# A change to a kernel

A Trainium2 kernel in raw Bass. Each change is traced through the code before it is run; then its result is given, and at the end why.

## The inputs

From the reference program:

~~~python
D_MODEL = 1024
BATCH = 1
SEQ = 256
DEPTH = 2
CHUNK = 64
N_A_LAYERS = DEPTH // 2
N_B_LAYERS = DEPTH - N_A_LAYERS
GMLP_BLOCK = 128
GMLP_WIDTH = D_MODEL
GMLP_GROUPS = 8
GMLP_GROUP_DIM = GMLP_WIDTH // GMLP_GROUPS
N_HEADS = 16
HEAD_DIM = D_MODEL // N_HEADS
LEFT_CHUNKS = 8
BAND = (LEFT_CHUNKS + 1) * CHUNK
PAD = LEFT_CHUNKS * CHUNK
REL_CLIP = 128
REL_SIZE = 2 * REL_CLIP + 1
D_FF = ((8 * D_MODEL // 3 + 127) // 128) * 128
CONV_WIDTH = 3
EPS = 1e-6
NEG_INF = -1e30
HEAD_DIM_2 = 64
N_HEADS_2 = D_MODEL // HEAD_DIM_2
FOX_HEADS = N_HEADS_2 // 2
SWA_HEADS = N_HEADS_2 - FOX_HEADS
SWA_KV_HEADS = max(1, SWA_HEADS // 4)
SWA_WINDOW = 128
Q_BLOCK = 128
DSA_HEADS = N_HEADS_2
DSA_KV_HEADS = max(1, DSA_HEADS // 4)
IDX_HEADS = 8
IDX_DIM = 64
DSA_TOPK_MAX = 256
D_FF_2 = 2816
N_EXPERTS = 8
TOP_K = 2
D_FF_EXPERT = 1408
ROPE_THETA = 10000.0
NORM_EPS = 1e-6
N_EVEN = (DEPTH + 1) // 2
N_ODD = DEPTH // 2
EVEN_IN = sum(EVEN_SPLITS)
ODD_IN = sum(ODD_SPLITS)
def setup_inputs(seed=0):
    out = dict(first_inputs(seed))
    for name, value in second_inputs(seed + 1).items():
        if name != "x":
            out[name + "_2"] = value
    return out
def setup_inputs(seed=0):
    import zlib
    import numpy as np
    out = dict(_drawn_inputs(seed))
    spreads = {}
    factors = {'a_v_norm_g': 3.639,
     'a_b_s': 3.695,
     'kv_norm_g': 4.077,
     'b_norm_g': 8.0,
     'f_conv_b': 3.828,
     'e_norm_mix_2': 3.711,
     'e_sinks_2': 6.449,
     'o_norm_mix_2': 3.004,
     'o_router_b_2': 20.397,
     'o_norm_ffn_2': 3.457}
    for name, (base, spread) in spreads.items():
        noise = np.random.default_rng([zlib.crc32(name.encode()), seed]).standard_normal(out[name].shape)
        drawn = base * np.exp(spread * noise) if base else spread * noise
        out[name] = __import__('jax').numpy.asarray(drawn.astype(out[name].dtype))
    for name, factor in factors.items():
        out[name] = (out[name] * factor).astype(out[name].dtype)
    return out
~~~

## The kernel

This version passes the check below. Parts that the changes do not touch are left out, as marked.

~~~python
from contextlib import ExitStack
import concourse.bass as bass
from concourse import mybir
F32 = mybir.dt.float32
F32R = mybir.dt.float32r
I32 = mybir.dt.int32
U32 = mybir.dt.uint32
ALU = mybir.AluOpType
ACT = mybir.ActivationFunctionType
AXX = mybir.AxisListType.X
P = 128
D = 1024
S = 256
NT = S // P
KT = D // P
DH = 64
NH = D // DH
FF = 2816
FK = FF // P
FE = 1408
NE = 8
W = 512
SLOT = 2048
RAW = 6
SPL = 6
LEAD = 3
AHEAD = 2
MORE = 3
EXP = 18
# ... lines 30 to 56 left out
C_AB = C_BS + KT
# ... lines 58 to 70 left out
        self.width, self.kind, self.q, self.at, self.qat, self.ada = [], [], [], {}, {}, []
        self.nq = 0
        def add(widths, behind=()):
# ... lines 74 to 118 left out
class Tally:
    def __init__(self):
        self.n, self.per, self.i = {}, {}, None
    def up(self, name, k=1):
        self.n[name] = self.n.get(name, 0) + k
        return self(name)
# ... lines 125 to 127 left out
    def loop(self, i, **per):
        self.i, self.per, self.start = i, per, dict(self.n)
# ... lines 130 to 135 left out
def build_program(nc, x_in, cols_in, rows_in, c_in, vg_in, fg1_in, fg_in, pos_in, ws_in, toep_in, rw_in, stream_in, out):
    PL = Plan()
    AT, QAT = PL.at, PL.qat
    ctx = ExitStack()
    with ctx:
        def sb(name, shape, dt=F32):
            return ctx.enter_context(nc.sbuf_tensor(name, shape, dt))
        sems = {}
        def sem(name):
            if name not in sems:
                sems[name] = ctx.enter_context(nc.semaphore(name))
            return sems[name]
        def low(q):
            return wlo[:, PL.s_of[q] % RAW, :]
        with nc.sbuf_tensor("ahi", [P, FK, S], F32R) as ahi, nc.sbuf_tensor("alo", [P, FK, S], F32R) as alo:
            pass
        af = sb("attn_scratch", [P, FK * S])[:, :]
        lf = sb("head_scratch", [P, FK * S])[:, :]
        h = sb("h", [P, NT, D])
        xhi = sb("xhi", [P, KT, S], F32R)
        xlo = sb("xlo", [P, KT, S], F32R)
        with nc.sbuf_tensor("wlo", [P, RAW, SLOT], F32R) as wlo:
            pass
        raw = sb("raw", [P, RAW, SLOT])
        whi = sb("whi", [P, SPL, SLOT], F32R)
        gates = sb("gates", [P, 2, D])
        ident = sb("ident", [P, P])
        ones = sb("ones", [P, P])
# ... lines 164 to 169 left out
        scl2 = sb("scl", [P, 2, 2, KT])
        shf2 = sb("shf", [P, 2, 2, KT])
        gcol = sb("gcol", [P, 2, 2, KT])
        c_row = sb("c_row", [P, D])
        st = sb("st", [P, 64])
        cosT = sb("cosT", [P, NT, DH // 2])
        sinT = sb("sinT", [P, NT, DH // 2])
        posi = sb("posi", [P, NT], I32)
        ps = ctx.enter_context(nc.psum_tensor("ps", [P, 8, 512], F32))
# ... lines 179 to 187 stand in the diff
        g2 = sb("g2", [P, NT, 4])
# ... lines 189 to 194 stand in the diff
        to = tok[:, 0:NT * O_IN].rearrange("p (t d) -> p t d", t=NT)
        xT_c = tok[:, 2 * NT * D:3 * NT * D].rearrange("p (k s) -> p k s", k=KT)
        ab = tok[:, 2048:3072].rearrange("p (t c) -> p t c", t=NT)
        conv = tok[:, 3072:4096].rearrange("p (f s) -> p f s", f=4)
        sg = tok[:, 4096:4608].rearrange("p (f s) -> p f s", f=2)
        bias = af[:, 0:NH * S].rearrange("p (h k) -> p h k", h=NH)
# ... lines 201 to 226 left out
        gt = af[:, 3968:4480].rearrange("p (t k) -> p t k", t=NT)
        eq = af[:, 4480:4992].rearrange("p (t k) -> p t k", t=NT)
        dsab = score
        rws = af[:, 0:KT * NE].rearrange("p (k e) -> p k e", k=KT)
# ... lines 231 to 243 stand in the diff
        def pair(n, w=W):
            return ps[:, 2 * n:2 * n + 2, 0:w]
        def trb(b):
            return ps[:, 6 + b, :].rearrange("p (k s) -> p k s", k=2)
        block = ctx.enter_context(nc.Block())
# ... lines 249 to 265 left out
            eng.wait_ge(sem("lo_done"), PL.s_of[q] + 1 if i is None else i * per + (PL.s_of[q] + 1))
        @block.sync
        def _(sp):
            for t in range(NT):
                sp.dma_start(h[:, t, :], x_in[0, t * P:(t + 1) * P, :]).then_inc(sem(f"x_landed{t}"), 16)
            def load(s, i=None, src=None):
                if s >= RAW:
                    if PL.kind[s - RAW] == "a":
                        sp.wait_ge(sem("lo_done"), s - RAW + 1)
                    else:
                        done = PL.q[s - RAW] + 1
                        sp.wait_ge(sem("w_used"), done if i is None else i * EXP + done)
                w = PL.width[s]
                src = s if src is None else src
                at = stream_in[src, :, 0:w] if i is None else stream_in[bass.ds(i * EXP + src, 1), :, 0:w].rearrange("o p n -> p (o n)")
# ... lines 281 to 294 left out
            sp.wait_ge(sem("counted"), 1)
            most = sp.value_load(count[0:1, NE:NE + 1])
            with sp.If(most > P):
                with sp.Fori(0, NE) as i:
# ... lines 299 to 302 left out
                    with sp.Else():
                        step = 16 * (EXP // RAW)
                        for s in range(AT["more"], AT["more"] + RAW):
                            sp.wait_ge(sem(f"landed{s % RAW}"), i * step + 16 * (s // RAW))
                            sp.sem_inc(sem(f"landed{s % RAW}"), step)
# ... lines 308 to 313 left out
        @block.gpsimd
        def _(g):
            g.memset(ident[:, :], 0.0).then_inc(sem("pool"), 1)
# ... lines 317 to 323 stand in the diff
            g.affine_select(out=tri[:, :], in_=ones[:, :], compare_op=ALU.is_ge, fill=0.0, base=0,
                            pattern=[[1, P]], channel_multiplier=-1).then_inc(sem("consts"), 1)
            g.affine_select(out=causal[:, P:S], in_=causal[:, P:S], compare_op=ALU.is_ge, fill=NEG, base=0,
                            pattern=[[-1, P]], channel_multiplier=1).then_inc(sem("consts"), 1)
            g.affine_select(out=window[:, P:S], in_=window[:, P:S], compare_op=ALU.is_ge, fill=NEG, base=0,
                            pattern=[[-1, P]], channel_multiplier=1).then_inc(sem("consts"), 1)
            g.affine_select(out=window[:, 0:P], in_=window[:, 0:P], compare_op=ALU.is_gt, fill=NEG, base=0,
                            pattern=[[1, P]], channel_multiplier=-1).then_inc(sem("consts"), 1)
            g.dma_start(rw[:, :, :], rw_in.rearrange("(k p) e -> p k e", p=P)).then_inc(sem("rw_landed"), 16)
            g.wait_ge(sem("h_added"), 4)
            g.dma_start(bias, toep_in).then_inc(sem("toep_landed"), 16)
# ... lines 335 to 340 stand in the diff
            T = Tally()
            pos = [0]
            late_x = [False]
            def mm3(o, xh, xl, wh, wl, start, stop):
                pe.matmul(o, xh, wh, start=start, stop=False)
                pe.matmul(o, xh, wl, start=False, stop=False)
                return pe.matmul(o, xl, wh, start=False, stop=stop)
            chunk_n = [0]
            def product(width, kt, xh, xl, at_slot=None, early=False, mid=None, after=None, parts=None):
# ... lines 350 to 355 left out
                for j, n in enumerate(parts):
# ... lines 357 to 363 left out
                    for t in range(NT):
                        for k in range(n):
                            kk = k0 + k
                            last = mm3(ps[:, 2 * pr_ + t, 0:width], xh[:, kk, t * P:(t + 1) * P], xl[:, kk, t * P:(t + 1) * P],
# ... lines 368 to 372 left out
                    last.then_inc(sem("w_used"), 1)
# ... lines 374 to 393 left out
            def tail(src, wait=None):
                pe.wait_ge(sem("tr_free"), T("tr"))
                for t in range(NT):
                    if t and wait:
                        wait()
                    for k in range(4):
                        last = pe.transpose(trb(k // 2)[:, k % 2, t * P:(t + 1) * P], src[:, t, k * P:(k + 1) * P], ident[:, :])
# ... lines 401 to 403 left out
                for r in range(2):
                    pe.wait_ge(sem("tr_free"), T("tr", 1))
                    for t in range(NT):
                        for k in range(2):
                            kk = 4 + 2 * r + k
                            last = pe.transpose(trb(r)[:, k, t * P:(t + 1) * P], src[:, t, kk * P:(kk + 1) * P], ident[:, :])
                    last.then_inc(sem("tr"), 1)
                    T.up("tr")
            def rounds(srcs, first=0):
                for r in range(0, len(srcs), 2):
# ... lines 414 to 416 left out
                    for k in range(r, min(r + 2, len(srcs))):
                        for t in range(NT):
                            src = srcs[k](t)
                            last = pe.transpose(trb(n % 2)[0:src.shape[1], k - r, t * P:(t + 1) * P], src, ident[:, :])
                    last.then_inc(sem("tr"), 1)
                    T.up("tr")
            def normed_product(src, after=None):
# ... lines 424 to 448 left out
                for t in range(NT):
                    for j in range(2):
# ... lines 451 to 456 left out
                        for k in range(4):
# ... lines 458 to 460 left out
                            kk = 4 * j + k
                            last = mm3(ps[:, 2 * pr_ + t, :], xhi[:, kk, t * P:(t + 1) * P], xlo[:, kk, t * P:(t + 1) * P],
                                       wh[:, k, :], wl[:, k, :], kk == 0, kk == KT - 1)
                        if t:
                            last.then_inc(sem("w_used"), 1)
# ... lines 466 to 474 left out
            def transposes(n, i=None):
                pe.wait_ge(sem("tok_ready"), T.up("tok_ready"))
                pe.wait_ge(sem("tr_free"), T("tr"))
                for f in range(n):
                    for t in range(NT):
                        last = pe.transpose(ps[:, 6 + f // 2, (f % 2) * S + t * P:(f % 2) * S + (t + 1) * P],
# ... lines 481 to 736 left out
            def keep_on(n):
                for _ in range(n):
                    pe.matmul(ps[:, 2 * (chunk_n[0] % 2), 0:S], tri[:, :], causal[:, :], start=True, stop=True)
# ... lines 740 to 750 left out
            keep_on(4)
            pe.wait_ge(sem("member"), 1)
            pe.matmul(ps[:, 4, 32:32 + NE], tri[:, :], member[:, 0, :], start=True, stop=True)
# ... lines 754 to 778 stand in the diff
                T.up("x_gt")
            def scatter(gated=False):
                T.up("x_y")
                if not gated:
                    pe.wait_ge(sem("y_copied"), T("x_y"))
                for n in range(2):
                    if gated:
                        pe.wait_ge(sem("yg_split"), T.up("x_ys"))
# ... lines 787 to 790 left out
                    m.then_inc(sem("y_psum"), 1)
            def hidden(j, i):
                w = W if j < 5 else 256
                if j == 3:
                    pe.wait_ge(sem("gt_copied"), T("x_gt"))
                for hf in range(2):
                    s = pos[0]
                    pos[0] += 1
                    if j == 0:
                        pe.wait_ge(sem("xg_ready"), T.up("x_s"))
                    wait_lo(pe, s, i, EXP)
                    wh = whi[:, s % SPL, 0:4 * w].rearrange("p (k n) -> p k n", k=4)
                    wl = low(s)[:, 0:4 * w].rearrange("p (k n) -> p k n", k=4)
                    for k in range(4):
                        kk = 4 * hf + k
                        m = mm3(ps[:, (2, 0, 1)[j % 3], 0:w], xhi[:, kk, 0:P], xlo[:, kk, 0:P], wh[:, k, :], wl[:, k, :],
                                kk == 0, kk == KT - 1)
                    m.then_inc(sem("w_used"), 1)
            def turn(j):
                pe.wait_ge(sem("x_tok"), T.up("x_acc") + 1)
                pe.wait_ge(sem("x_tr_free"), T("x_tr", -1))
                for f in range(2 if j < 5 else 1):
# ... lines 813 to 824 stand in the diff
                    pos[0] += 1
                    pe.wait_ge(sem("x_a"), T.up("x_a"))
                    wait_lo(pe, s, i, EXP)
# ... lines 828 to 834 stand in the diff
                hidden(0, i)
                if not first:
                    scatter()
                hidden(1, i)
                turn(0)
                turn_places()
# ... lines 841 to 857 stand in the diff
            expert(0, last=True)
            for _ in range(6):
                pe.matmul(ps[:, 2, 0:P], tri[:, :], ones[:, :], start=True, stop=True)
            scatter(gated=True)
            pe.wait_ge(sem("counted"), 1)
# ... lines 863 to 874 stand in the diff
                                turn(j - 1)
                            if j == 1:
                                turn_places()
                        out_of(i)
# ... lines 879 to 885 stand in the diff
        def _(act):
            T = Tally()
            act.dma_start(posi[:, :], pos_in).then_inc(sem("rows_landed"), 16)
            act.dma_start(rows[:, :], rows_in.to_broadcast([P, R_END])).then_inc(sem("rows_landed"), 16)
# ... lines 890 to 893 left out
            def split(n, i=None, per=0):
                while pos[0] < min(n, top[0]):
                    q = pos[0]
                    pos[0] += 1
                    s = PL.s_of[q]
                    w = PL.width[s]
                    act.wait_ge(sem(f"landed{s % RAW}"), 16 * (s // RAW + 1) if i is None else i * (16 * (EXP // RAW)) + 16 * (s // RAW + 1))
                    if q >= SPL:
                        act.wait_ge(sem("w_used"), q - SPL + 1 if i is None else i * per + (q - SPL + 1))
                    act.activation(whi[:, q % SPL, 0:w], raw[:, s % RAW, 0:w], ACT.Copy).then_inc(sem("hi_done"), 1)
# ... lines 904 to 939 left out
                act.wait_ge(sem("w_used"), used[0])
# ... lines 941 to 974 left out
            def residual_normed(kt, layer, part, gained=False):
# ... lines 976 to 995 left out
                for t in range(NT):
# ... lines 997 to 1004 left out
                    for k in range(4, KT):
                        m = act.activation(xT_c[:, k, t * P:(t + 1) * P], ps[:, 7, (k - 4) * P:(k - 3) * P], ACT.Identity,
                                           scale=scl2[:, layer, part, k:k + 1], bias=shf2[:, layer, part, k:k + 1])
                    m.then_inc(sem("tr_free"), 1)
            def conv_ffn(layer):
# ... lines 1010 to 1017 left out
                def convolve(j, between=lambda: None):
                    act.wait_ge(sem("tr"), T.up("tr"))
                    act.wait_ge(sem("conv_used"), T("conv_used"))
                    for f in range(4):
                        c = (f % 2) + (f // 2) * FK + 2 * j
                        sc, bi = cols[:, cw + 4 * FK + c:cw + 4 * FK + c + 1], cols[:, cb + c:cb + c + 1]
                        m = act.activation(conv[:, f, :], ps[:, 6 + f // 2, (f % 2) * S:(f % 2 + 1) * S], ACT.Identity,
                                           scale=sc, bias=bi)
# ... lines 1026 to 1234 left out
            for t in range(NT):
# ... lines 1236 to 1238 left out
                act.activation(xT_c[:, 4:KT, t * P:(t + 1) * P], ps[:, 6 + t, :].rearrange("p (k s) -> p k s", k=4), ACT.Copy)\
                    .then_inc(sem("tr_free"), 1)
            act.wait_ge(sem("ms"), T.up("ms"))
            act.activation(st[:, 4:6], st[:, 2:4], ACT.Sqrt).then_inc(sem("rms"), 1)
# ... lines 1243 to 1263 stand in the diff
                split(used[0] + MORE, i, EXP)
                act.wait_ge(sem("w_used"), i * EXP + used[0])
                act.wait_ge(sem("x_tok"), T("x_sg", -1))
                act.activation(sgx[:, 0:m], ps[:, (2, 0, 1)[j % 3], m:2 * m], ACT.Silu).then_inc(sem("x_silu"), 1)
                T.up("x_sg")
            def places():
                act.wait_ge(sem("gt_psum"), T.up("x_gt"))
                act.activation(GT, ps[:, 2, 0:S].rearrange("p (t i) -> p t i", t=NT), ACT.Copy).then_inc(sem("gt_copied"), 1)
# ... lines 1272 to 1278 stand in the diff
                split(used[0] + MORE, i, EXP)
                if not first:
                    act.wait_ge(sem("y_psum"), T.up("x_y", 2))
                if gated:
                    for n in range(2):
                        act.wait_ge(sem("yg"), T.up("x_yg"))
                        act.activation(yhi[:, 4 * n:4 * n + 4, :], yg[:, n * W:(n + 1) * W].rearrange("p (k c) -> p k c", c=P), ACT.Copy)\
                            .then_inc(sem("yg_hi"), 1)
# ... lines 1287 to 1294 stand in the diff
                act.activation(st[:, 30:31], ones[:, 0:1], ACT.Silu)
                for j in range(6):
                    silu(j, i)
                    if j > 0:
                        hi_of(j - 1)
# ... lines 1300 to 1315 stand in the diff
            used[0] += EXP * (NE - 3)
# ... lines 1317 to 1332 stand in the diff
                                hi_of(j - 1)
                            if j == 1:
                                places()
                        split(used[0] + 4, i, EXP)
                        hi_of(5)
# ... lines 1338 to 1344 stand in the diff
            for n in range(2):
                for t in range(NT):
# ... lines 1347 to 1352 left out
            for n in range(2):
                c = slice(n * W, (n + 1) * W)
                act.activation(TA[:, 0, c], macc[:, 0, c], ACT.Copy, scale=st[:, 6:7]).then_inc(sem("out_first"), 1)
        @block.vector
        def _(dve):
# ... lines 1358 to 1360 left out
            def link(ins):
                ins.then_inc(sem("dve"), 1)
                dve.wait_ge(sem("dve"), T.up("dve"))
            top = [QAT["end"]]
            seen = [0]
            def split(n, i=None, per=0):
                while pos[0] < min(n, top[0]):
                    q = pos[0]
                    pos[0] += 1
                    s = PL.s_of[q]
                    w = PL.width[s]
                    dve.wait_ge(sem("hi_done"), q + 1 if i is None else i * per + (q + 1))
                    dve.tensor_tensor(low(q)[:, 0:w], raw[:, s % RAW, 0:w], whi[:, q % SPL, 0:w].bitcast(F32),
                                      ALU.subtract).then_inc(sem("lo_done"), 1)
                    if s + 1 < len(PL.kind) and PL.kind[s + 1] == "a":
                        modulate(s + 1)
            def modulate(s):
                at, layer, n = PL.ada[seen[0]]
# ... lines 1379 to 1383 left out
                for b in range(2):
# ... lines 1385 to 1387 left out
                    at = C_AB + layer * 6 * KT + blk
                    m = dve.tensor_tensor_reduce(wk, wk, c_row[:, :], 1.0, cols[:, at:at + 1], ALU.mult, ALU.add,
                                                 (shf2, scl2, gcol)[kind][:, layer, part, k:k + 1])
                m.then_inc(sem("lo_done"), 1)
                if seen[0] % ADA == 0:
                    dve.wait_ge(sem("lo_done"), s + 1)
                    for part in range(2):
                        at = (C_GEM, C_GEF, C_GOM, C_GOF)[2 * layer + part]
# ... lines 1396 to 1402 left out
                    dve.wait_ge(sem("w_used"), used[0])
# ... lines 1404 to 1424 left out
                        dve.wait_ge(sem("w_used"), used[0] - 1 + r // 2)
# ... lines 1426 to 1461 left out
                        dve.wait_ge(sem("w_used"), used[0])
# ... lines 1463 to 1466 left out
            def residual_normed(kt, gate, layer, part, gained=False):
# ... lines 1468 to 1499 left out
                def halves(t, hf):
# ... lines 1501 to 1542 left out
                dve.wait_ge(sem("w_used"), used[0])
# ... lines 1544 to 1673 left out
            def rope(v, heads, t, rt=rt):
# ... lines 1675 to 1681 left out
                dve.tensor_tensor(r[2], x2, cb, ALU.mult)
                link(dve.tensor_tensor(r[3], x1, sb_, ALU.mult))
# ... lines 1684 to 1690 stand in the diff
                split(r + 1)
            tail(xT_c, (2,))
# ... lines 1693 to 1907 left out
                    dve.wait_ge(sem("w_used"), used[0])
# ... lines 1909 to 1930 left out
            of = lambda c: idxf[:, :, c:c + 1].to_broadcast([P, NT, NE])
            each = experts[:, :].unsqueeze(1).to_broadcast([P, NT, NE])
            cb = comb[:, :, :]
# ... lines 1934 to 1939 stand in the diff
                dve.scalar_tensor_tensor(tlo[:, t, :], h[:, t, :], st[:, 6 + t:7 + t], thi[:, t, :].bitcast(F32), ALU.mult, ALU.subtract)\
                    .then_inc(sem("tokens_split"), 1)
# ... lines 1942 to 1968 stand in the diff
                split(used[0] + MORE, i, EXP)
                dve.wait_ge(sem("x_silu"), T.up("x_silu"))
                dve.tensor_tensor(abx[:, j % 2, 0:m], ps[:, (2, 0, 1)[j % 3], 0:m], sgx[:, 0:m], ALU.mult).then_inc(sem("x_tok"), 1)
# ... lines 1972 to 1979 stand in the diff
                dve.wait_ge(sem("y_hi"), T.up("y_hi"))
                dve.tensor_tensor(ylo, ps[:, 3:5, :].rearrange("p n (k c) -> p (n k) c", c=P), yhi.bitcast(F32), ALU.subtract)\
                    .then_inc(sem("y_copied"), 1)
            def gate_output(i):
                dve.wait_ge(sem("w_used"), i * EXP + used[0])
# ... lines 1985 to 1987 left out
                for n in range(2):
                    dve.wait_ge(sem("yg_hi"), T.up("x_yh"))
                    k = slice(4 * n, 4 * n + 4)
                    dve.tensor_tensor(ylo[:, k, :], yg[:, n * W:(n + 1) * W].rearrange("p (k c) -> p k c", c=P),
                                      yhi[:, k, :].bitcast(F32), ALU.subtract).then_inc(sem("yg_split"), 1)
            def add_expert(i, n):
                dve.wait_ge(sem("y_psum"), T.up("x_y"))
# ... lines 1995 to 1997 left out
                m.then_inc(sem("y_added" if n else "y_left"), 1)
            def add_gated(i, name):
                for n in range(2):
                    dve.wait_ge(sem("y_psum"), T.up("x_y"))
# ... lines 2002 to 2007 left out
                    m.then_inc(sem(name), 1)
            def sum_into_h(t):
# ... lines 2010 to 2016 stand in the diff
            link(dve.tensor_tensor(g2[:, :, 3], g2[:, :, 1], g2[:, :, 2], ALU.mult))
            dve.tensor_tensor(cb, cb, g2[:, :, 2:3].to_broadcast([P, NT, NE]), ALU.mult)
# ... lines 2019 to 2026 stand in the diff
            def expert(i, first=False, last=False):
                one = lambda n: slice(n, n + 1) if first else slice(NE - 2 + n, NE - 1 + n) if last else bass.ds(i + n, 1)
                product(0, i)
# ... lines 2030 to 2033 left out
                for j in range(1, 6):
                    product(j, i)
                    lo_of(j - 1)
                    if j == 4:
                        if not last:
                            dve.wait_ge(sem("gt_copied"), T.up("x_gt"))
# ... lines 2040 to 2051 left out
                if last:
                    sum_into_h(1)
                    gate_output(i)
                else:
# ... lines 2056 to 2062 stand in the diff
            used[0] += EXP * (NE - 3)
            top[0] = QAT["more"]
            expert(0, last=True)
            assert pos[0] == used[0] == QAT["more"]
            most = dve.value_load(count[0:1, NE:NE + 1])
            with dve.If(most > P):
# ... lines 2069 to 2075 stand in the diff
                        find_places(bass.ds(i + NE, 1))
                        split_gathered()
# ... lines 2078 to 2084 left out
                        split(used[0], i, EXP)
                        gate_output(i)
# ... lines 2087 to 2093 stand in the diff
                dve.wait_ge(sem("y_added"), 2 * NE)
                dve.sem_inc(sem("h_end"), 2 * NT)
# ... lines 2096 to 2102 stand in the diff
            dve.wait_ge(sem("h_end"), 2 * NT)
            dve.tensor_tensor(macc[:, 0, :], h[:, 0, :], gates[:, 0, :], ALU.mult).then_inc(sem("end_gain"), 1)
# ... lines 2105 to 2115 left out
def stream_of(a):
    import numpy as np
    pl = Plan()
    out = np.zeros((pl.at["more"], P, SLOT), np.float32)
    place = [0]
# ... lines 2121 to 2132 left out
    def side_by_side(up, gate, width=256):
# ... lines 2134 to 2151 left out
        both = side_by_side(a["o_exp_up_2"][0][e], a["o_exp_gate_2"][0][e]).reshape(KT, P, -1)
# ... lines 2153 to 2190 left out
~~~

## The check

Each version is built for the chip and then run in the instruction-level simulator with its race detector on. The run must end, and the outputs must be finite and agree with the reference within bounds. A version can fail by a data race, a semaphore race, a deadlock, NaN or inf, wrong values, a read of memory that it has not written, or a refusal by the build. The simulator fills memory that was never written with NaN and refuses most reads of bytes that still belong to an earlier tile.

## Change 1, to the kernel above

~~~diff
--- before.py
+++ after.py
@@ -179,9 +179,12 @@
         comb = sb("comb", [P, NT, NE])
         member = sb("member", [P, NT, NE])
         place = sb("place", [P, NT, 2 * NE])
-        count = sb("count", [1, NE + 1], I32)
-        iotai = sb("iotai", [P, P], I32)
-        iota = sb("iota", [P, P])
+        seat = sb("seat", [P, NT, NE])
+        seat8 = sb("seat8", [P, NT, 8])
+        lower = sb("lower", [P, 2, NT, NE])
+        count = sb("count", [1, 2 * NE + 1], I32)
+        iotai = sb("iotai", [P, W], I32)
+        iota = sb("iota", [P, W])
         mx8 = sb("mx8", [P, NT, 8])
         ix8 = sb("ix8", [P, NT, 8], U32)
         idxf = sb("idxf", [P, NT, 8])
@@ -189,6 +192,8 @@
         sx = sb("sx", [P, 2, 4, NT, 4])
         eqe = sb("eqe", [P, NT, NE])
         experts = sb("experts", [P, NE])
+        with nc.sbuf_tensor("token_halves", [P, 2 * NT * D], F32R) as halves:
+            pass
         tok = sb("tok", [P, 3 * NT * D])
         TA, TB, TC = (tok[:, n * NT * D:(n + 1) * NT * D].rearrange("p (t d) -> p t d", t=NT) for n in range(3))
         te = tok[:, 0:NT * E_W].rearrange("p (t d) -> p t d", t=NT)
@@ -231,13 +236,18 @@
         rt_add = st[:, 48:48 + NE]
         macc = TB
         xg = tok[:, 0:KT * P].rearrange("p (k s) -> p k s", k=KT)
-        xt = tok[:, 4608:5632]
-        thi = alo[:, FE // P:FE // P + 8, :].rearrange("p (t k) s -> p t (k s)", t=NT)
-        tlo = ahi[:, FE // P + 1:FE // P + 9, :].rearrange("p (t k) s -> p t (k s)", t=NT)
+        fa = ahi[:, :, :].rearrange("p k s -> p (k s)")
+        fl = alo[:, :, :].rearrange("p k s -> p (k s)")
+        ehi = fa[:, 0:FE].rearrange("p (k s) -> p k s", s=P)
+        elo = fl[:, 0:FE].rearrange("p (k s) -> p k s", s=P)
+        GT = fa[:, 1408:1664].rearrange("p (t i) -> p t i", t=NT)
+        G = fa[:, 1664:1920].rearrange("p (t j) -> p t j", t=NT)
+        everyone = [x.rearrange("p (k c) -> p k c", k=4) for x in (af[:, 1920:4480], lf[:, 1408:3968])]
+        seats = fl[:, 3968:4992].rearrange("p (t c) -> p t c", t=NT)
+        tlo, thi = (halves[:, n * NT * D:(n + 1) * NT * D].rearrange("p (t d) -> p t d", t=NT) for n in range(2))
         sgx = tok[:, 4096:4352]
         abx = tok[:, KT * P:KT * P + W].rearrange("p (b c) -> p b c", b=2)
-        G = ahi[:, FE // P + 9, :].rearrange("p (t j) -> p t j", t=NT)
-        GT = ahi[:, FE // P, :].rearrange("p (t i) -> p t i", t=NT)
+        BLOCK_BANK = (5, 7, 6, 1, 0, 5, 7, 6)
         yhi, ylo = xhi[:, :, P:S], xlo[:, :, P:S]
         yg = tok[:, 4608:5632]
         rt_logit = st[:, 32:48].rearrange("p (t e) -> p t e", t=NT)
@@ -317,7 +327,7 @@
             g.memset(ones[:, :], 1.0).then_inc(sem("pool"), 1)
             g.memset(causal[:, :], 0.0).then_inc(sem("pool"), 1)
             g.memset(window[:, :], 0.0).then_inc(sem("pool"), 1)
-            g.iota(iotai[:, :], [[1, P]], base=1, channel_multiplier=0).then_inc(sem("pool"), 1)
+            g.iota(iotai[:, :], [[1, W]], base=1, channel_multiplier=0).then_inc(sem("pool"), 1)
             g.wait_ge(sem("pool"), 5)
             g.affine_select(out=ident[:, :], in_=ident[:, :], compare_op=ALU.not_equal, fill=1.0, base=0,
                             pattern=[[-1, P]], channel_multiplier=1).then_inc(sem("consts"), 1)
@@ -335,6 +345,9 @@
             g.wait_ge(sem("toep_landed"), 16)
             g.memset(bias[0:DH, :, P + DH:S], NEG).then_inc(sem("bias_ready"), 1)
             g.wait_ge(sem("h_added"), 7 * NT)
+            for b in range(2):
+                m = g.memset(everyone[b][:, :, W:W + P], 0.0)
+            m.then_inc(sem("padded"), 1)
             g.dma_start(gates[:, 0, :], fg_in.to_broadcast([P, D])).then_inc(sem("fg_landed"), 16)
         @block.tensor
         def _(pe):
@@ -754,25 +767,25 @@
             pe.matmul(ps[:, 4, 40:40 + NE], ones[:, :], member[:, 0, :], start=True, stop=False)
             pe.matmul(ps[:, 4, 40:40 + NE], tri[:, :], member[:, 1, :], start=False, stop=True).then_inc(sem("ranks"), 1)
             pe.matmul(ps[:, 3, 0:NE], ones[:, :], member[:, 0, :], start=True, stop=False)
-            pe.matmul(ps[:, 3, 0:NE], ones[:, :], member[:, 1, :], start=False, stop=True).then_inc(sem("counts"), 1)
+            pe.matmul(ps[:, 3, 0:NE], ones[:, :], member[:, 1, :], start=False, stop=True)
+            pe.wait_ge(sem("lower"), 1)
+            for n in range(2 * NT):
+                m = pe.matmul(ps[:, 3, NE:2 * NE], ones[:, :], lower[:, n // 2, n % 2, :], start=n == 0, stop=n == 2 * NT - 1)
+            m.then_inc(sem("offsets"), 1)
             pe.wait_ge(sem("tokens_split"), NT)
-            T.n.update(x_acc=0, x_tr=0, x_g=0, x_y=0, x_s=0, x_a=0, x_gt=0, x_ys=0, x_xt=0)
-            def gather():
+            T.n.update(x_acc=0, x_tr=0, x_g=0, x_y=0, x_s=0, x_a=0, x_gt=0, x_ys=0)
+            def gather_everyone():
+                pe.wait_ge(sem("seated"), 1)
+                for k in range(KT):
+                    if k >= 5:
+                        pe.wait_ge(sem(("even_blocks", "odd_blocks")[(k - 5) % 2]), (k - 5) // 2 + 1)
+                    c = slice(k * P, (k + 1) * P)
+                    for t in range(NT):
+                        pe.matmul(ps[:, BLOCK_BANK[k], :], thi[:, t, c], seats[:, t, :], start=t == 0, stop=False)
+                        m = pe.matmul(ps[:, BLOCK_BANK[k], :], tlo[:, t, c], seats[:, t, :], start=False, stop=t == NT - 1)
+                    m.then_inc(sem("block"), 1)
+            def turn_places():
                 pe.wait_ge(sem("places"), T.up("x_g"))
-                pe.wait_ge(sem("g_taken"), T("x_g"))
-                for b in range(2):
-                    c = slice(b * W, (b + 1) * W)
-                    for t in range(NT):
-                        pe.matmul(ps[:, 5 + 2 * b, :], G[:, t, :], thi[:, t, c], start=t == 0, stop=False)
-                        m = pe.matmul(ps[:, 5 + 2 * b, :], G[:, t, :], tlo[:, t, c], start=False, stop=t == NT - 1)
-                    m.then_inc(sem("g_psum"), 1)
-            def turn_gathered():
-                for b in range(2):
-                    pe.wait_ge(sem("xt_copied"), T.up("x_xt"))
-                    for k in range(4):
-                        m = pe.transpose(ps[:, 5 + 2 * b, k * P:(k + 1) * P], xt[:, (4 * b + k) * P:(4 * b + k + 1) * P], ident[:, :])
-                    m.then_inc(sem("g_turned"), 1)
-            def turn_places():
                 for t in range(NT):
                     m = pe.transpose(ps[:, 2, t * P:(t + 1) * P], G[:, t, :].bitcast(F32), ident[:, :])
                 m.then_inc(sem("gt_psum"), 1)
@@ -813,12 +826,10 @@
                     m = pe.transpose(ps[:, 6, f * P:(f + 1) * P], abx[:, j % 2, f * P:(f + 1) * P], ident[:, :])
                 m.then_inc(sem("x_tr"), 1)
                 T.up("x_tr")
-            def out_of(i, first=False, turn_next=False):
+            def out_of(i, first=False):
                 if not first:
                     pe.wait_ge(sem("y_added"), T("x_y"))
                 for j in range(6):
-                    if j == 1 and turn_next:
-                        turn_gathered()
                     if j == 2:
                         turn(5)
                     s = pos[0]
@@ -828,7 +839,7 @@
                     for k in range(2 * j, min(2 * j + 2, FE // P)):
                         for n in range(2):
                             a = (k - 2 * j) * D + n * W
-                            m = mm3(ps[:, 3 + n, :], ahi[:, k, 0:P], alo[:, k, 0:P], whi[:, s % SPL, a:a + W],
+                            m = mm3(ps[:, 3 + n, :], ehi[:, k, :], elo[:, k, :], whi[:, s % SPL, a:a + W],
                                     low(s)[:, a:a + W], k == 0, k == FE // P - 1)
                     m.then_inc(sem("w_used"), 1)
             def expert(i, first=False, last=False):
@@ -841,17 +852,11 @@
                 for j in range(2, 6):
                     hidden(j, i)
                     turn(j - 1)
-                if not last:
-                    if not first:
-                        pe.wait_ge(sem("y_left"), T("x_y"))
-                    gather()
-                out_of(i, first, turn_next=not last)
-            gather()
-            turn_gathered()
-            keep_on(6)
+                out_of(i, first)
+            gather_everyone()
             expert(0, first=True)
             with pe.Fori(0, NE - 2) as i:
-                T.loop(i, x_acc=6, x_tr=6, x_g=1, x_xt=2, x_y=1, x_a=6, x_s=2, x_gt=1)
+                T.loop(i, x_acc=6, x_tr=6, x_g=1, x_y=1, x_a=6, x_s=2, x_gt=1)
                 expert(i)
                 T.end(NE - 2)
             pos[0] += EXP * (NE - 3)
@@ -863,12 +868,10 @@
             most = pe.value_load(count[0:1, NE:NE + 1])
             with pe.If(most > P):
                 with pe.Fori(0, NE) as i:
-                    T.loop(i, x_acc=6, x_tr=6, x_g=1, x_xt=2, x_y=1, x_a=6, x_s=2, x_gt=1, x_ys=2)
+                    T.loop(i, x_acc=6, x_tr=6, x_g=1, x_y=1, x_a=6, x_s=2, x_gt=1, x_ys=2)
                     n = pe.value_load(count[0:1, bass.ds(i, 1)])
                     with pe.If(n > P):
                         pe.wait_ge(sem("y_added"), T("x_y"))
-                        gather()
-                        turn_gathered()
                         for j in range(6):
                             hidden(j, i)
                             if j:
@@ -879,7 +882,7 @@
                         scatter(gated=True)
                     with pe.Else():
                         pe.drain()
-                        for name, k in (("g_psum", 2), ("g_turned", 2), ("x_tr", 6), ("gt_psum", 1), ("w_used", EXP), ("y_psum", 2)):
+                        for name, k in (("x_tr", 6), ("gt_psum", 1), ("w_used", EXP), ("y_psum", 2)):
                             pe.sem_inc(sem(name), k)
                     T.end(NE)
         @block.scalar
@@ -1243,21 +1246,21 @@
             act.wait_ge(sem("rt_rinv"), 1)
             for t in range(NT):
                 act.activation(thi[:, t, :], h[:, t, :], ACT.Copy, scale=st[:, 6 + t:7 + t]).then_inc(sem("tokens"), 1)
-            T.n.update(x_tr=0, x_g=0, x_y=0, x_sg=0, x_gt=0, x_yg=0, x_gp=0)
-            def copy_gathered():
-                for b in range(2):
-                    act.wait_ge(sem("g_psum"), T.up("x_gp"))
-                    act.activation(xt[:, b * W:(b + 1) * W], ps[:, 5 + 2 * b, :], ACT.Copy).then_inc(sem("xt_copied"), 1)
-            def take_gathered(between=lambda: None):
+            T.n.update(x_tr=0, x_y=0, x_sg=0, x_gt=0, x_yg=0)
+            def take_everyone():
+                for k in range(0, KT, 2):
+                    act.wait_ge(sem("block"), k + 1)
+                    act.activation(everyone[k // 4][:, k % 4, 0:W], ps[:, BLOCK_BANK[k], :], ACT.Identity, scale=scl2[:, 1, 1, k:k + 1],
+                                   bias=shf2[:, 1, 1, k:k + 1]).then_inc(sem("even_blocks"), 1)
+            def take_gathered(e, past=0, between=lambda: None):
+                at = act.value_load(count[0:1, e], min_val=0, max_val=W - past)
                 for b in range(2):
                     if b:
                         between()
-                    act.wait_ge(sem("g_turned"), T.up("x_g"))
-                    for k in range(4):
-                        kk = 4 * b + k
-                        m = act.activation(xg[:, kk, :], ps[:, 5 + 2 * b, k * P:(k + 1) * P], ACT.Identity,
-                                           scale=scl2[:, 1, 1, kk:kk + 1], bias=shf2[:, 1, 1, kk:kk + 1])
-                    m.then_inc(sem("xg"), 1)
+                    k = slice(4 * b, 4 * b + 4)
+                    x = everyone[b][:, :, bass.ds(at + past, P)]
+                    act.activation(xg[:, k, :], x, ACT.Copy)
+                    act.activation(xhi[:, k, 0:P], x, ACT.Copy).then_inc(sem("xg"), 1)
             def silu(j, i):
                 m = 256 if j < 5 else P
                 used[0] += 2
@@ -1272,7 +1275,7 @@
             def hi_of(j):
                 f = 2 if j < 5 else 1
                 act.wait_ge(sem("x_tr"), T.up("x_tr"))
-                act.activation(ahi[:, 2 * j:2 * j + f, 0:P], ps[:, 6, 0:f * P].rearrange("p (f s) -> p f s", f=f), ACT.Copy)\
+                act.activation(ehi[:, 2 * j:2 * j + f, :], ps[:, 6, 0:f * P].rearrange("p (f s) -> p f s", f=f), ACT.Copy)\
                     .then_inc(sem("x_hi"), 1)
             def output(i, first=False, gated=False):
                 used[0] += 6
@@ -1287,8 +1290,11 @@
                 else:
                     act.wait_ge(sem("w_used"), i * EXP + used[0])
                     act.activation(yhi, ps[:, 3:5, :].rearrange("p n (k c) -> p (n k) c", c=P), ACT.Copy).then_inc(sem("y_hi"), 1)
-            copy_gathered()
-            take_gathered()
+            take_everyone()
+            for b in range(2):
+                act.wait_ge(sem("odd_blocks"), 2 * b + 2)
+                act.wait_ge(sem("even_blocks"), 2 * b + 2)
+                act.activation(xhi[:, 4 * b:4 * b + 4, 0:P], everyone[b][:, :, 0:P], ACT.Copy).then_inc(sem("xg"), 1)
             act.wait_ge(sem("g2"), 1)
             act.activation(g2[:, :, 1], g2[:, :, 0], ACT.Exp).then_inc(sem("g2_act"), 1)
             def expert(i, first=False, last=False):
@@ -1300,16 +1306,19 @@
                     if j == 1:
                         places()
                 if not last:
-                    copy_gathered()
+                    if first:
+                        act.wait_ge(sem("counted"), 1)
+                        act.wait_ge(sem("padded"), 1)
                     split(used[0] + MORE + 1, i, EXP)
-                    take_gathered(lambda: split(used[0] + MORE + 2, i, EXP))
+                    e = NE + 1 + (1 if first else 2)
+                    take_gathered(slice(e, e + 1) if first else bass.ds(i + e, 1), between=lambda: split(used[0] + MORE + 2, i, EXP))
                 else:
                     split(used[0] + MORE + 2, i, EXP)
                 hi_of(5)
                 output(i, first, gated=last)
             expert(0, first=True)
             with act.Fori(0, NE - 2) as i:
-                T.loop(i, x_tr=6, x_g=2, x_gp=2, x_y=2, x_sg=6, x_gt=1)
+                T.loop(i, x_tr=6, x_y=2, x_sg=6, x_gt=1)
                 expert(i)
                 T.end(NE - 2)
             pos[0] += EXP * (NE - 3)
@@ -1317,16 +1326,14 @@
             top[0] = QAT["more"]
             expert(0, last=True)
             assert pos[0] == used[0] == QAT["more"]
-            act.wait_ge(sem("counted"), 1)
             most = act.value_load(count[0:1, NE:NE + 1])
             with act.If(most > P):
                 with act.Fori(0, NE) as i:
-                    T.loop(i, x_tr=6, x_g=2, x_gp=2, x_y=2, x_sg=6, x_gt=1, x_yg=2)
+                    T.loop(i, x_tr=6, x_y=2, x_sg=6, x_gt=1, x_yg=2)
                     n = act.value_load(count[0:1, bass.ds(i, 1)])
                     with act.If(n > P):
                         top[0] = used[0] + EXP
-                        copy_gathered()
-                        take_gathered()
+                        take_gathered(bass.ds(i + (NE + 1), 1), past=P)
                         for j in range(6):
                             silu(j, i)
                             if j > 0:
@@ -1338,7 +1345,7 @@
                         output(i, gated=True)
                     with act.Else():
                         act.drain()
-                        for name, k in (("xt_copied", 2), ("xg", 2), ("hi_done", EXP), ("x_silu", 6), ("gt_copied", 1), ("x_hi", 6), ("yg_hi", 2)):
+                        for name, k in (("xg", 2), ("hi_done", EXP), ("x_silu", 6), ("gt_copied", 1), ("x_hi", 6), ("yg_hi", 2)):
                             act.sem_inc(sem(name), k)
                     T.end(NE)
             act.activation(st[:, 26:27], ones[:, 0:1], ACT.Sqrt)
@@ -1684,7 +1691,7 @@
                 dve.tensor_tensor(x1, r[0], r[1], ALU.subtract)
                 link(dve.tensor_tensor(x2, r[2], r[3], ALU.add))
             dve.sem_inc(sem("conv_used"), 1)
-            for name in ("g_taken", "x_tr_free", "x_tok"):
+            for name in ("x_tr_free", "x_tok"):
                 dve.sem_inc(sem(name), 1)
             for r in range(2):
                 tail(xT_c, (r,))
@@ -1934,6 +1941,9 @@
             dve.tensor_tensor(cb, each, of(0), ALU.is_equal)
             link(dve.tensor_tensor(eqe[:, :, :], each, of(1), ALU.is_equal))
             dve.tensor_tensor(member[:, :, :], cb, eqe[:, :, :], ALU.add).then_inc(sem("member"), 1)
+            for c in range(2):
+                m = dve.tensor_tensor(lower[:, c], each, of(c), ALU.is_gt)
+            m.then_inc(sem("lower"), 1)
             dve.tensor_tensor(g2[:, :, 0], mx8[:, :, 1], mx8[:, :, 0], ALU.subtract).then_inc(sem("g2"), 1)
             for t in range(NT):
                 dve.wait_ge(sem("tokens"), t + 1)
@@ -1942,27 +1952,39 @@
             dve.wait_ge(sem("ranks"), 1)
             pl = place[:, :, 0:NE]
             link(dve.tensor_tensor(pl, ps[:, 4, 32:48].rearrange("p (t e) -> p t e", t=NT), member[:, :, :], ALU.mult))
+            dve.wait_ge(sem("offsets"), 1)
+            link(dve.tensor_tensor(seat[:, :, :], ps[:, 3, NE:2 * NE].unsqueeze(1).to_broadcast([P, NT, NE]), pl, ALU.add))
+            link(dve.tensor_tensor(seat[:, :, :], seat[:, :, :], member[:, :, :], ALU.mult))
             for t in range(NT):
-                m = dve.tensor_scalar(G[:, t, :], iota[:, :], place[:, t, 0:1], None, ALU.is_equal)
-            m.then_inc(sem("places"), 1)
+                m = dve.max(seat8[:, t, :], seat[:, t, :])
+            link(m)
+            for t in range(NT):
+                m = dve.tensor_scalar(seats[:, t, :], iota[:, :], seat8[:, t, 0:1], None, ALU.is_equal)
+            link(m)
+            for t in range(NT):
+                m = dve.scalar_tensor_tensor(seats[:, t, :], iota[:, :], seat8[:, t, 1:2], seats[:, t, :].bitcast(F32),
+                                             ALU.is_equal, ALU.add)
+            m.then_inc(sem("seated"), 1)
             assert used[0] == QAT["moe"] and seen[0] == 2 * ADA
             T.n.update(x_g=0, x_tr=0, x_xg=0, x_y=0, x_silu=0, x_tok=0, x_hi=0, x_a=0, x_added=0, x_gt=0, x_yh=0)
             def find_places(c):
                 for t in range(NT):
-                    m = dve.tensor_scalar(G[:, t, :], iota[:, :], place[:, t, c], None, ALU.is_equal)
+                    m = dve.tensor_scalar(G[:, t, :], iota[:, 0:P], place[:, t, c], None, ALU.is_equal)
                 m.then_inc(sem("places"), 1)
-            def split_gathered(between=lambda: None):
+            def take_everyone():
+                for k in range(1, KT, 2):
+                    dve.wait_ge(sem("block"), k + 1)
+                    dve.tensor_scalar(everyone[k // 4][:, k % 4, 0:W], ps[:, BLOCK_BANK[k], :], scl2[:, 1, 1, k:k + 1],
+                                      shf2[:, 1, 1, k:k + 1], ALU.mult, ALU.add).then_inc(sem("odd_blocks"), 1)
+            def split_gathered(between=lambda: None, first=False):
                 for b in range(2):
                     if b:
                         between()
                     dve.wait_ge(sem("xg"), T.up("x_xg"))
                     k = slice(4 * b, 4 * b + 4)
-                    link(dve.tensor_copy(xhi[:, k, 0:P], xg[:, k, :]))
-                    dve.tensor_tensor(xlo[:, k, 0:P], xg[:, k, :], xhi[:, k, 0:P].bitcast(F32), ALU.subtract)\
-                        .then_inc(sem("xg_ready"), 1)
+                    x = everyone[b][:, :, 0:P] if first else xg[:, k, :]
+                    dve.tensor_tensor(xlo[:, k, 0:P], x, xhi[:, k, 0:P].bitcast(F32), ALU.subtract).then_inc(sem("xg_ready"), 1)
                 T.up("xg_ready", 2)
-                dve.wait_ge(sem("xg_ready"), T("xg_ready"))
-                dve.sem_inc(sem("g_taken"), 1)
             def product(j, i):
                 m = 256 if j < 5 else P
                 used[0] += 2
@@ -1972,8 +1994,8 @@
             def lo_of(j):
                 f = 2 if j < 5 else 1
                 dve.wait_ge(sem("x_hi"), T.up("x_hi"))
-                dve.tensor_tensor(alo[:, 2 * j:2 * j + f, 0:P], ps[:, 6, 0:f * P].rearrange("p (f s) -> p f s", f=f),
-                                  ahi[:, 2 * j:2 * j + f, 0:P].bitcast(F32), ALU.subtract).then_inc(sem("x_a"), 1)
+                dve.tensor_tensor(elo[:, 2 * j:2 * j + f, :], ps[:, 6, 0:f * P].rearrange("p (f s) -> p f s", f=f),
+                                  ehi[:, 2 * j:2 * j + f, :].bitcast(F32), ALU.subtract).then_inc(sem("x_a"), 1)
                 dve.wait_ge(sem("x_a"), T.up("x_a"))
                 dve.sem_inc(sem("x_tr_free"), 1)
             def lo_of_output():
@@ -2010,7 +2032,9 @@
                 link(dve.tensor_tensor(macc[:, t, :], macc[:, t, :], gates[:, 1, :], ALU.mult))
                 link(dve.tensor_tensor(h[:, t, :], macc[:, t, :], h[:, t, :], ALU.add))
             T.n["xg_ready"] = 0
-            split_gathered()
+            take_everyone()
+            split_gathered(first=True)
+            find_places(slice(0, 1))
             dve.wait_ge(sem("g2_act"), 1)
             link(dve.tensor_scalar(g2[:, :, 2], g2[:, :, 1], 1.0, None, ALU.add))
             link(dve.reciprocal(g2[:, :, 2], g2[:, :, 2]))
@@ -2019,8 +2043,8 @@
             link(dve.tensor_tensor(eqe[:, :, :], eqe[:, :, :], g2[:, :, 3:4].to_broadcast([P, NT, NE]), ALU.mult))
             dve.tensor_tensor(cb, cb, eqe[:, :, :], ALU.add)
             dve.tensor_scalar(place[:, :, NE:2 * NE], pl, -float(P), None, ALU.add)
-            dve.wait_ge(sem("counts"), 1)
             dve.tensor_reduce(st[0:1, 27:28], ps[0:1, 3, 0:NE], AXX, ALU.max)
+            dve.tensor_copy(count[:, NE + 1:2 * NE + 1], ps[0:1, 3, NE:2 * NE])
             link(dve.tensor_copy(count[:, 0:NE], ps[0:1, 3, 0:NE]))
             dve.tensor_copy(count[:, NE:NE + 1], st[0:1, 27:28]).then_inc(sem("counted"), 1)
             dve.wait_ge(sem("counted"), 1)
@@ -2056,7 +2080,7 @@
                     lo_of_output()
             expert(0, first=True)
             with dve.Fori(0, NE - 2) as i:
-                T.loop(i, x_xg=2, x_silu=6, x_hi=6, x_a=6, x_y=2, y_hi=1, dve=2, xg_ready=2, x_tr=0, x_gt=1)
+                T.loop(i, x_xg=2, x_silu=6, x_hi=6, x_a=6, x_y=2, y_hi=1, xg_ready=2, x_tr=0, x_gt=1)
                 expert(i)
                 T.end(NE - 2)
             pos[0] += EXP * (NE - 3)
@@ -2069,7 +2093,7 @@
                 at_last = T("x_y")
                 add_gated(slice(NE - 1, NE), "y_added")
                 with dve.Fori(0, NE) as i:
-                    T.loop(i, x_xg=2, x_silu=6, x_hi=6, x_a=6, x_y=2, x_yh=2, dve=2, xg_ready=2)
+                    T.loop(i, x_xg=2, x_silu=6, x_hi=6, x_a=6, x_y=2, x_yh=2, xg_ready=2)
                     n = dve.value_load(count[0:1, bass.ds(i, 1)])
                     with dve.If(n > P):
                         top[0] = used[0] + EXP
@@ -2087,7 +2111,7 @@
                         add_gated(bass.ds(i, 1), "y_added")
                     with dve.Else():
                         dve.drain()
-                        for name, k in (("places", 1), ("dve", 2), ("xg_ready", 2), ("g_taken", 1), ("lo_done", EXP), ("x_tok", 6),
+                        for name, k in (("places", 1), ("xg_ready", 2), ("lo_done", EXP), ("x_tok", 6),
                                         ("x_a", 6), ("x_tr_free", 6), ("yg", 2), ("yg_split", 2), ("y_added", 1)):
                             dve.sem_inc(sem(name), k)
                     T.end(NE)
@@ -2096,7 +2120,6 @@
             with dve.Else():
                 T.n["x_y"] = at_last
                 add_gated(slice(NE - 1, NE), "h_end")
-                dve.sem_inc(sem("dve"), 2 * NE)
             dve.wait_ge(sem("sq"), T.up("sq", NT))
             dve.tensor_scalar(st[:, 28:30], st[:, 0:2], 1.0 / D, EPS, ALU.mult, ALU.add).then_inc(sem("ms_half"), 1)
             dve.wait_ge(sem("fg_landed"), 16)
~~~

### Trace

1. The hunks, in order.
- SBUF: adds `seat`, `seat8`, `lower`; `count` grows to 17 words; `iotai`, `iota` grow to 512 columns.
- New F32R alias `halves` [P, 4096], released just before `tok` is allocated.
- Views: `ehi`, `GT`, `G` in `ahi`; `elo`, `seats` in `alo`; `everyone` in `af`, `lf`; `tlo`, `thi` in `halves`; `BLOCK_BANK`.
- Pool: wider iota; two memsets of `everyone[b][:, :, 512:640]`; semaphore `padded`.
- PE: offset matmuls into `ps[:, 3, 8:16]`; `counts` becomes `offsets`; `gather_everyone`; `gather`, `turn_gathered`, `keep_on(6)` and the `y_left` wait go; the `places` wait moves to `turn_places`.
- ACT: `take_everyone`, new `take_gathered` writing `xg` and `xhi`; waits on `counted`, `padded`.
- DVE: `lower`, `seat`, `seats`, `take_everyone`, shorter `split_gathered`; `g_taken` and the loop's `dve` counts go.

2. What does `halves` overlay? The idiom `with nc.sbuf_tensor(...) as halves: pass` followed by `tok = sb(...)` puts both at one address, as with `ahi`/`af` and `wlo`/`raw`. All elements are 4 bytes. `tlo` is n = 0, so it covers `tok[:, 0:2048]`; `thi` covers `tok[:, 2048:4096]`. `TA` is `tok[0:2048]`, `macc = TB` is `tok[2048:4096]`, `xg` is `tok[0:1024]`, `abx` is `tok[1024:1536]`. So `tlo` shares bytes with `xg` and `abx`, and `thi` with `macc`.

3. Are `thi`/`tlo` overwritten while still needed? Their only PE reader is now `gather_everyone`, whose last matmul gives `block` = 8. DVE waits `block >= 8` at k = 7 of `take_everyone`, before any `product` writes `abx` or any expert writes `macc`. ACT waits `odd_blocks >= 4` before its first expert; that count follows DVE's wait on `block` 8, and `xg` is first written at the end of that expert. Both overwrites come after the last read. In the other direction, ACT's write of `thi` lands on the old `xT_c` or TB users. `xT_c = tok[4096:6144]` lies outside `halves`. The last users of TA and TB are in lines left out.

4. Layout in `af`/`lf`. In `ahi`: `ehi` 0:1408, `GT` 1408:1664, `G` 1664:1920, `everyone[0]` 1920:4480 (4 × 640 = 2560). In `alo`: `elo` 0:1408, `everyone[1]` 1408:3968, `seats` 3968:4992 (2 × 512). All are disjoint and under 5632. `rws = af[0:64]` lies below 1920. The memsets follow `g.wait_ge(sem("h_added"), 7 * NT)`; `gt` and `eq` at `af[3968:4992]` overlap the pad 4352:4480 but belong to attention, ahead of that residual add by name. Whether the last FFN-side use of `af`/`lf` precedes count 14 is in lines left out; the same wait already guards `gates[:, 0, :]`.

5. Pool neighbours. The two memsets write different tensors, and only the second increments `padded`. The Trainium skill, GPSIMD Engine Reference, states that each Q7 core runs its partitions in order and an instruction completes when all eight cores are done. The first memset's writes carry no increment of their own, so this rests on per-engine order; ACT reads them much later, behind `padded >= 1`.

6. Bank 3. The counts group writes columns 0:8, then the offsets group starts in 8:16. Its `start` clears bits, not data, and the counts group is finished, so the counts survive. `lower[:, n // 2, n % 2, :]` runs over (c, t) = (0,0), (0,1), (1,0), (1,1). `is_gt(each, of(c))` sums the picks with expert index below e, the exclusive offset. The removed `counts` wait is replaced by DVE's earlier `wait_ge(sem("offsets"), 1)`, set by a later matmul. DVE's reads of bank 3 end at `counted`; PE next writes bank 3 in `out_of`, after `x_a` from later DVE work.

7. Values. Rank is 1-based, as is iota with `base=1`. `seat` = (offset + rank) × member lies in 1..512; the top two of `max` are the two seats. Column j of `seats` marks seat j + 1, so expert e begins at column offset_e. ACT loads `count[NE + 1 + e]`: word 10 for expert 1, i + 11 for i = 0..5, words 11..16. In the overflow loop the word is i + 9, `at <= 384`, and the read ends at most at 640. Columns past the expert's count hold other tokens or zeros, finite, and `GT` masks them.

8. `BLOCK_BANK` reuse. k = 0..4 use banks 5, 7, 6, 1, 0. k = 5 (bank 5) waits `even_blocks >= 1` (k = 0 read). k = 6 (bank 7) waits `odd_blocks >= 1` (k = 1). k = 7 (bank 6) waits `even_blocks >= 2` (k = 2). Each matches. Afterwards `hidden(0)` waits `xg_ready` 1 and 2; `xg` 2 follows `odd_blocks` 4 and `even_blocks` 4, so banks 0, 1, 6 are free. First writes of banks 5, 7, 6, 1, 0 follow `seated`, behind DVE's earlier work; ACT's `xT_c` copy out of banks 6 and 7 precedes `tokens`, hence `tokens_split`.

9. Same-engine reads. ACT's first `xhi` copy waits its own `even_blocks`. DVE's `split_gathered(first=True)` reads its own `everyone` writes behind `xg`, which follows `odd_blocks`. `seat`, `seat8`, `seats` are linked. In `take_gathered` the `xg` copy has no increment; the next ACT instruction carries it, and the ScalarE queue is strict FIFO.

10. The writer of `xhi[:, k, 0:P]` moves to ACT. Is PE's read in `hidden(5)` done? `silu(5)` waits `w_used >= i * EXP + used[0]`, which covers it. DVE's read of `xg` and `xhi` from the previous trip ends at `xg_ready`, which PE waits on in `hidden(0)`, then `w_used`, then ACT. The order holds transitively.

11. `places` and `G`. PE waits `places` 1 at expert 0; DVE's `find_places(slice(0, 1))` supplies it. Later calls follow `gt_copied`, so `G` is not rewritten under the transposes. Count: 1 + 7 calls against 8 waits. In the overflow loop, `find_places` for the first trip follows `add_gated`, behind PE's scatter. `place[:, :, 0:NE]` was linked before its read.

12. Removed `dve` counts. The link in `split_gathered` goes, with `dve=2` in both loops, the `("dve", 2)` Else entry and the final `2 * NE`. They agree, provided no other link sits in those bodies; step 1's old count of exactly 2 per trip says none does. The removed `y_left` wait guarded banks 5 and 7 against the gather. `scatter` writes them again only in the next expert, after `out_of` waited `y_added`. `y_left` is still incremented, harmlessly. `even_blocks`, `odd_blocks`, `block`, `xg` each have one incrementing engine.

13. Space and legality. Growth is 3 KiB for the iotas plus about 300 bytes; the total cannot be formed. The register-offset read `everyone[b][:, :, bass.ds(at + past, P)]` is an fp32 SBUF input. The F32R matmul has N = 512, one bank. ACT's `value_load` follows `counted`.

14. Weighing. No printed line gives a fault. The riskiest new access is PE's reuse of banks 5, 7, 6, closed by the `k >= 5` wait; the `halves` overlay is closed by `block` 8. Doubts remain over SBUF space, the unflagged first memset and `xg` copy, and unseen users of `tok`. The forecast is a pass.

Verdict before the run: it passes the check (chance of passing: 62 in 100).

### Result

The version passed the check. It also gave the right result on a Trainium2 chip.

## Why change 1 passed

A near version failed with a data race:

~~~text
PsumBankConflict: PSUM bank conflict (core 0): DVE READ(ps) and the earlier PE WRITE(ps) both use PSUM bank 4, partitions 0-31, and nothing orders them: the earlier instruction is PE instruction #4675 and engine DVE is only synchronized with PE instructions through #4669.
Prior Instruction I-6195 :  PE Matmult out=[dt.float32@ps_set+2104:[[4096, 128], [1, 8]]] in=[dt.float32@member_set+8:[[16, 128], [1, 8]], dt.float32@ones_set:[[128, 128], [1, 128]]] start_tensor_calc=False stop_tensor_calc=True tile_size=(128, 128) tile_position=(0, 0)  update:S[counts]++1
[cut]
~~~

From that version to this one (the hunks that bear on the fault; one other is left out):

~~~diff
--- before.py
+++ after.py
@@ -248,5 +248,5 @@
         sgx = tok[:, 4096:4352]
         abx = tok[:, KT * P:KT * P + W].rearrange("p (b c) -> p b c", b=2)
-        BLOCK_BANK = (5, 7, 6, 3, 1, 0, 5, 7)
+        BLOCK_BANK = (5, 7, 6, 1, 0, 5, 7, 6)
         yhi, ylo = xhi[:, :, P:S], xlo[:, :, P:S]
         yg = tok[:, 4608:5632]
@@ -767,10 +767,10 @@
             pe.matmul(ps[:, 4, 40:40 + NE], ones[:, :], member[:, 0, :], start=True, stop=False)
             pe.matmul(ps[:, 4, 40:40 + NE], tri[:, :], member[:, 1, :], start=False, stop=True).then_inc(sem("ranks"), 1)
+            pe.matmul(ps[:, 3, 0:NE], ones[:, :], member[:, 0, :], start=True, stop=False)
+            pe.matmul(ps[:, 3, 0:NE], ones[:, :], member[:, 1, :], start=False, stop=True)
             pe.wait_ge(sem("lower"), 1)
             for n in range(2 * NT):
-                m = pe.matmul(ps[:, 4, 48:48 + NE], ones[:, :], lower[:, n // 2, n % 2, :], start=n == 0, stop=n == 2 * NT - 1)
+                m = pe.matmul(ps[:, 3, NE:2 * NE], ones[:, :], lower[:, n // 2, n % 2, :], start=n == 0, stop=n == 2 * NT - 1)
             m.then_inc(sem("offsets"), 1)
-            pe.matmul(ps[:, 4, 56:56 + NE], ones[:, :], member[:, 0, :], start=True, stop=False)
-            pe.matmul(ps[:, 4, 56:56 + NE], ones[:, :], member[:, 1, :], start=False, stop=True).then_inc(sem("counts"), 1)
             pe.wait_ge(sem("tokens_split"), NT)
             T.n.update(x_acc=0, x_tr=0, x_g=0, x_y=0, x_s=0, x_a=0, x_gt=0, x_ys=0)
@@ -1954,5 +1954,5 @@
             link(dve.tensor_tensor(pl, ps[:, 4, 32:48].rearrange("p (t e) -> p t e", t=NT), member[:, :, :], ALU.mult))
             dve.wait_ge(sem("offsets"), 1)
-            link(dve.tensor_tensor(seat[:, :, :], ps[:, 4, 48:48 + NE].unsqueeze(1).to_broadcast([P, NT, NE]), pl, ALU.add))
+            link(dve.tensor_tensor(seat[:, :, :], ps[:, 3, NE:2 * NE].unsqueeze(1).to_broadcast([P, NT, NE]), pl, ALU.add))
             link(dve.tensor_tensor(seat[:, :, :], seat[:, :, :], member[:, :, :], ALU.mult))
             for t in range(NT):
@@ -2044,8 +2044,7 @@
             dve.tensor_tensor(cb, cb, eqe[:, :, :], ALU.add)
             dve.tensor_scalar(place[:, :, NE:2 * NE], pl, -float(P), None, ALU.add)
-            dve.wait_ge(sem("counts"), 1)
-            dve.tensor_reduce(st[0:1, 27:28], ps[0:1, 4, 56:56 + NE], AXX, ALU.max)
-            dve.tensor_copy(count[:, NE + 1:2 * NE + 1], ps[0:1, 4, 48:48 + NE])
-            link(dve.tensor_copy(count[:, 0:NE], ps[0:1, 4, 56:56 + NE]))
+            dve.tensor_reduce(st[0:1, 27:28], ps[0:1, 3, 0:NE], AXX, ALU.max)
+            dve.tensor_copy(count[:, NE + 1:2 * NE + 1], ps[0:1, 3, NE:2 * NE])
+            link(dve.tensor_copy(count[:, 0:NE], ps[0:1, 3, 0:NE]))
             dve.tensor_copy(count[:, NE:NE + 1], st[0:1, 27:28]).then_inc(sem("counted"), 1)
             dve.wait_ge(sem("counted"), 1)
~~~

The change adds small PE sums that DVE reads while PE keeps working. The deciding rule is in the Trainium skill, PSUM — Partial Sum Buffer: two engines on one bank and quadrant collide even at disjoint columns. The message applies the same rule.

The near version put offsets at `ps[:, 4, 48:48 + NE]` and counts at `ps[:, 4, 56:56 + NE]`, in the bank of the ranks. The prior instruction is the last counts matmul: offset 2104 = 4 × 512 + 56, with `S[counts]++1`. DVE was ordered only through #4669, six before #4675, which fits four offset and two counts matmuls after the `ranks` increment. So the DVE read is likely `ps[:, 4, 32:48]` behind `dve.wait_ge(sem("ranks"), 1)`.

Here both sums go to bank 3, as the counts did in the original kernel, and no printed line writes bank 4 between `ranks` and `out_of`. The counts matmuls come before the offset group, so `m.then_inc(sem("offsets"), 1)` sits on the last write, and matmuls complete in order (same page). `dve.wait_ge(sem("offsets"), 1)` precedes every DVE read of these sums in bank 3. `BLOCK_BANK` now omits bank 3, which DVE still reads after `take_everyone`; `out_of` rewrites it only behind `x_a`.

The trace in hindsight. The forecast was right. Step 6 decided it, by closing bank 3 with `offsets`. Bank 4 after `ranks` was never examined, and step 14 ranked the reuse of banks 5, 7, 6 as riskiest instead.

Step 4 is false in "`gt` and `eq` … overlap the pad 4352:4480": only `gt` (3968:4480) does, since `eq` starts at 4480. Step 3 is false in "ACT's write of `thi` lands on the old `xT_c`", as its own next sentence shows: `thi` covers `tok[:, 2048:4096]` and `xT_c` starts at 4096. Step 7 is false in "lies in 1..512" for the experts that a token did not pick, where the product with `member` gives 0. Step 12 credits step 1 with the old count of 2 per trip, but only the diff's `dve=2` gives it.

Steps 3, 4, 11 (the seven calls) and 12 (`scatter` writing banks 5 and 7) rested on left-out lines; step 2 on inferred allocator behaviour. The build settles SBUF space. The race detector accepted the `tok` overlay, the unflagged memset and the `xg` copy; the chip run gave the right result once.

To carry over. When a change adds matmul outputs to spare columns of a PSUM bank that another engine reads, check that the reader's wait is on the last PE write to that bank, not only to its own columns, and that no later PE write reaches the bank until the reads end.
